# A change to a kernel

A Trainium2 kernel in raw Bass. Each change is traced through the code before it is run; then its result is given, and at the end why.

## The inputs

From the reference program:

~~~python
D_MODEL = 1024
BATCH = 1
SEQ = 256
DEPTH = 2
CHUNK = 64
Q_BLOCK = 128
NORM_EPS = 1e-6
NEG_INF = -1e30
N_EVEN = (DEPTH + 1) // 2
N_ODD = DEPTH // 2
RWKV_HEAD_DIM = 64
RWKV_WIDTH = D_MODEL // 2
RWKV_HEADS = RWKV_WIDTH // RWKV_HEAD_DIM
DECAY_LORA = 64
ICLR_LORA = 64
GATE_LORA = 160
RWKV_GN_EPS = 1e-5 * RWKV_HEAD_DIM
RWKV_SPLITS = (RWKV_WIDTH, 2 * RWKV_WIDTH, 3 * RWKV_WIDTH,
               3 * RWKV_WIDTH + DECAY_LORA, 3 * RWKV_WIDTH + DECAY_LORA + ICLR_LORA)
RWKV_COLS = 3 * RWKV_WIDTH + DECAY_LORA + ICLR_LORA + GATE_LORA
S5_WIDTH = D_MODEL - RWKV_WIDTH
S5_GROUP = 16
S5_GROUPS = S5_WIDTH // S5_GROUP
S5_STATE = 64
S5_DT_MIN = 1e-3
S5_DT_MAX = 1e-1
IN_COLS = RWKV_COLS + S5_WIDTH
MIX_WIDTH = RWKV_WIDTH + S5_WIDTH
DIFF_HEAD_DIM = 64
DIFF_V_DIM = 2 * DIFF_HEAD_DIM
DIFF_HEADS = D_MODEL // DIFF_V_DIM
DIFF_WIDTH = DIFF_HEADS * DIFF_V_DIM
MEM_LEN = 256
MEM_HEADS = 4
MEM_HEAD_DIM = D_MODEL // MEM_HEADS
D_FF = 2816
N_EXPERTS = 8
TOP_K = 2
def setup_inputs(seed=0):
    out = dict(first_inputs(seed))
    for name, value in second_inputs(seed + 1).items():
        if name != "x":
            out[name + "_2"] = value
    return out
def setup_inputs(seed=0):
    import zlib
    import numpy as np
    out = dict(_drawn_inputs(seed))
    spreads = {}
    factors = {'norm_xattn': 4.273,
     'norm_mem': 4.042,
     'xa_q_gain': 4.222,
     'xa_k_gain': 3.902,
     'rw_k_k': 8.0,
     's5_lam_re': 64.0,
     's5_b_glu': 2.932,
     'da_lam_q1': 4.105,
     'norm1_g_2': 5.443,
     'q_norm_g_2': 48.912,
     'k_norm_g_2': 44.296,
     'sg_norm_g_2': 64.0,
     'norm2_g_2': 21.605,
     'moe_b_router': 4.763,
     'sg_b_2': 8.0}
    for name, (base, spread) in spreads.items():
        noise = np.random.default_rng([zlib.crc32(name.encode()), seed]).standard_normal(out[name].shape)
        drawn = base * np.exp(spread * noise) if base else spread * noise
        out[name] = jnp.asarray(drawn.astype(out[name].dtype))
    for name, factor in factors.items():
        out[name] = (out[name] * factor).astype(out[name].dtype)
    return out
~~~

## The kernel

This version passes the check below. Parts that the changes do not touch are left out, as marked.

~~~python
import math
from contextlib import ExitStack
import numpy as np
import concourse.bass as bass
from concourse import mybir
F32 = mybir.dt.float32
F32R = mybir.dt.float32r
I32 = mybir.dt.int32
ALU = mybir.AluOpType
ACT = mybir.ActivationFunctionType
AX = mybir.AxisListType.X
D, S, M, P = 1024, 256, 256, 128
KT = D // P
CH = 256
# ... lines 15 to 20 left out
FF, FFE, NE = 2816, 3584, 8
RING, HALVES = 3, 4
# ... lines 23 to 91 left out
LAYER_W = sum(LAYER_WIDTHS.values())
def offsets(widths):
    at, out = 0, {}
# ... lines 95 to 136 left out
FF_STEPS = FF // CH
# ... lines 138 to 164 left out
class Place:
# ... lines 166 to 178 left out
    def value(self, k, offset=0, scale=1):
        v = (self.n[k] + offset) * scale
        for turn, per, _ in self.loops:
            if per.get(k):
                v = turn * (per[k] * scale) + v
        return v
    def add(self, k, by=1):
        self.n[k] += by
    def step(self, what):
        self.labels.append(what)
        self.add("meet")
        return self.value("meet", scale=3)
def build(nc, small, const, x_t, mem_t, w, out_t):
    ctx = ExitStack()
    with ctx:
# ... lines 194 to 197 left out
        ring = sb("ring", [P, RING, KT * 288])
# ... lines 199 to 212 left out
        def over(name, at, shape, dtype=F32):
# ... lines 214 to 227 left out
        ps = ctx.enter_context(nc.psum_tensor("ps", [P, 8, 512], F32))
        def sm(name, a=0, b=None):
            at, width = SMALL_AT[name]
            return small_sb[:, at + a:at + (width if b is None else b)]
        def lay(l, name, a=0, b=None):
            at, width = LAYER_AT[name]
            at += LAYERS_AT + l * LAYER_W
            return small_sb[:, at + a:at + (width if b is None else b)]
        def cst(name, a=0, b=None):
            at, width = CONST_AT[name]
            return const_sb[:, at + a:at + (width if b is None else b)]
        def slot(i, n=1):
            return arena[:, i:i + n, :].rearrange("p a b -> p (a b)")
        def tiles(ap, n=S):
            return ap.rearrange("p (t n) -> p t n", n=n)
        def flat(t):
            return t[:, :, :].rearrange("p a b -> p (a b)")
        def banks(b, n=1):
            return ps[:, b:b + n, :].rearrange("p a b -> p (a b)")
        def scalars(ap, shape):
            return ap.unsqueeze(2).to_broadcast(shape)
        def repeated(ap, shape):
            return ap.unsqueeze(1).to_broadcast(shape)
        mem_sb = tiles(slot(0, 2))
        aq, ak = tiles(slot(4, 2)), tiles(slot(6, 2))
        av = slot(8, 2).rearrange("p (b n) -> p b n", b=2)
        ae = tiles(slot(10, 2))
        apt = slot(12, 2).rearrange("p (k u n) -> p k u n", k=2, n=P)
        apt4 = slot(12).rearrange("p (k u n) -> p k u n", k=2, n=P)
        bias = tiles(slot(14, 2))
        mem_sq, k_sq, q_sq = tiles(slot(4, 2)), tiles(slot(0, 2)), tiles(slot(14, 2))
        def act_buf(f):
            return tiles(slot(4)[:, (f % 2) * 512:(f % 2) * 512 + 512])
        def silu_buf(f):
            return tiles(slot(5)[:, (f % 2) * 512:(f % 2) * 512 + 512])
        def gate_conv(f):
            return tiles(slot(6)[:, (f % 2) * 512:(f % 2) * 512 + 512])
        def up_conv(f):
            return tiles(slot(7)[:, (f % 2) * 512:(f % 2) * 512 + 512])
        q_root, shift = tiny[:, 32:40], tiny[:, 40:48]
        x_tok = rstd[:, :].rearrange("p (b n) -> p b n", b=2)
        rank_col = route[:, 0:2 * SLOTS].rearrange("p (b s) -> p b s", b=2)
        gate_col = route[:, 32:32 + 2 * SLOTS].rearrange("p (b s) -> p b s", b=2)
        gate_row = route[:, 64:67]
        def raw_piece(n):
            r = n % RAWS
            return ring[:, r, 0:2048] if r < RING else more_raw[:, :]
        def split_piece(n):
            b = n % SPLITS
            if b < 2:
                return [t[:, 2 * b:2 * b + 2, :].rearrange("p a n -> p (a n)") for t in (w_hi, w_lo)]
            return [t[:, b - 2, :] for t in (more_hi, more_lo)]
        def by64(ap):
            return ap.rearrange("p (j n) -> p j n", n=C)
        z12, zg = tiles(slot(0, 3)), tiles(slot(3)[:, 0:3 * S])
        shift_tmp = tiles(slot(4, 3))
        R_, K_, V_, G_, A_, LW_, CL_, KK_ = (slot(i) for i in range(8))
        ar = slot(8, 2).rearrange("p (j n) -> p j n", n=2 * C)
        BE_, KA_, T_, TT_, LT_, MT_, NT_, WT_ = (slot(i) for i in range(10, 18))
        beta, kappa, tri, tri_t = by64(BE_), by64(KA_), by64(T_), by64(TT_)
        neg_lt, m_t, neg_nt, w_t = by64(LT_), by64(MT_), by64(NT_), by64(WT_)
        alpha_tok, beta_tok, kappa_tok, v_tok = by64(K_), by64(BE_), by64(KA_), by64(rstd[:, 0:1024])
        xbuf, uv, tat, ubuf = by64(A_), by64(LW_), by64(CL_), by64(KK_)
        o_t = mix[:, 0:RT, :]
        work = rstd[:, 0:1024]
        state = by64(rstd[:, 1024:1024 + RT * C])
        chunk_decay = tiny[:, 48:64]
        u_t = mix[:, RT:2 * RT, :]
        e_re, e_im = tiles(slot(0, 4)), tiles(slot(4, 4))
        s5b = [tiles(slot(8 + i)) for i in range(8)]
        c_re, c_im = tiles(slot(16)[:, 0:512], 32), tiles(slot(16)[:, 512:1024], 32)
        def s5t(i):
            return tiny[:, 64 + 16 * i:80 + 16 * i]
        x2_hi = over("x2_hi", 0, [P, KT, S], F32R)
        x2_lo = over("x2_lo", 8192, [P, KT, S], F32R)
        qk = tiles(slot(4, 2)[:, 0:5 * S])
        v_tok2 = tiles(slot(5)[:, 256:512], P)
        sv_tok = tiles(slot(5)[:, 512:1024])
        q_r = tiles(slot(6, 2)[:, 0:6 * S])
# ... lines 307 to 313 stand in the diff
        head_root = tiles(rstd[:, S:6 * S])
        sv_root = tiny[:, 6:8]
        q_top, q_shift, q_total = ([tiny[:, 64 + 24 * qb + 8 * i:72 + 24 * qb + 8 * i] for qb in range(2)]
                                   for i in range(3))
        loaded = sem("loaded")
        mem_loaded = sem("mem_loaded")
        arrived = [sem(f"arrived{i}") for i in range(RING)]
        hi_ready = sem("hi_ready")
        lo_ready = sem("lo_ready")
        half_used = sem("half_used")
        chunk_used = sem("chunk_used")
        evacuated = sem("evacuated")
        met = sem("met")
        silu_done = sem("silu_done")
        conv_done = sem("conv_done")
        act_ready = sem("act_ready")
        result_ready = sem("result_ready")
        down_done = sem("down_done")
        squared = sem("squared")
        summed = sem("summed")
        rooted = sem("rooted")
        normed = sem("normed")
        x_high = sem("x_high")
        x_low = sem("x_low")
        mem_squared = sem("mem_squared")
        mem_summed = sem("mem_summed")
        mem_rooted = sem("mem_rooted")
        mem_normed = sem("mem_normed")
        mem_high = sem("mem_high")
        mem_low = sem("mem_low")
        k_squared = sem("k_squared")
        k_summed = sem("k_summed")
        k_rooted = sem("k_rooted")
        k_scaled = sem("k_scaled")
        q_squared = sem("q_squared")
        q_summed = sem("q_summed")
        q_rooted = sem("q_rooted")
        scored = sem("scored")
        shifted = sem("shifted")
        raised = sem("raised")
        probable = sem("probable")
        p_turned = sem("p_turned")
        p_copied = sem("p_copied")
        attended = sem("attended")
        o_high = sem("o_high")
        o_low = sem("o_low")
        heads_squared = sem("heads_squared")
        heads_summed = sem("heads_summed")
        heads_rooted = sem("heads_rooted")
        heads_scaled = sem("heads_scaled")
        heads_turned = sem("heads_turned")
        heads_rotated = sem("heads_rotated")
        pair_scored = sem("pair_scored")
        pair_shifted = sem("pair_shifted")
        pair_raised = sem("pair_raised")
        pair_summed = sem("pair_summed")
        pair_probable = sem("pair_probable")
        pair_turned = sem("pair_turned")
        pair_copied = sem("pair_copied")
        block_attended = sem("block_attended")
        sv_squared = sem("sv_squared")
        sv_normed = sem("sv_normed")
        gating_done = sem("gating_done")
        x2_done = sem("x2_done")
        x2_high = sem("x2_high")
        x2_low = sem("x2_low")
        arena_free = sem("arena_free")
        slots_known = sem("slots_known")
        piece_arrived = [sem(f"piece_arrived{i}") for i in range(RAWS)]
        piece_hi = sem("piece_hi")
        piece_lo = sem("piece_lo")
        piece_used = sem("piece_used")
        gate_silu = sem("gate_silu")
        prod_done = sem("prod_done")
        turned = sem("turned")
        turned_hi = sem("turned_hi")
        turned_lo = sem("turned_lo")
        y_high = sem("y_high")
        y_out = sem("y_out")
        sel_built = sem("sel_built")
        side_done = sem("side_done")
        side_high = sem("side_high")
# ... lines 396 to 401 stand in the diff
            for turn, per, _ in at.loops:
                assert per.get(key, 0) % RING == 0
                if per.get(key):
                    value = turn * (16 * per[key] // RING) + value
            return n % RING, arrived[n % RING], value
        def half_slot(at, half):
            for _, per, _ in at.loops:
                assert per.get("half", 0) % 2 == 0
            return (2 * at.n["half"] + half) % HALVES
        def stream(sp, at, src, width=CH, rows=KT):
# ... lines 412 to 418 stand in the diff
        def stream_columns(sp, at, src, first, last):
            for c in range(first, last, CH):
                stream(sp, at, src[:, c:c + CH])
        def stream_memory(sp, at, l):
            stream_columns(sp, at, w["xa_w_kv"][l], 0, D)
            stream_columns(sp, at, w["xa_w_q"][l], 0, D)
            stream_columns(sp, at, w["xa_w_kv"][l], D, 2 * D)
            stream_columns(sp, at, w["xa_w_o"][l], 0, D)
        def stream_ff(sp, at, gate, up, down):
            for f in range(FF_STEPS):
                stream(sp, at, gate[:, f * CH:(f + 1) * CH])
                stream(sp, at, up[:, f * CH:(f + 1) * CH])
                if f:
                    stream(sp, at, down[(f - 1) * CH:f * CH, :], D, 2)
            stream(sp, at, down[(FF_STEPS - 1) * CH:FF_STEPS * CH, :], D, 2)
        def stream_moe(sp, at):
            moe = w["moe"].rearrange("(e c p) n -> e c p n", c=6 * PER_SLOT, p=P)
            known = None
            def piece(n, g, part):
                e, f = divmod(g, PER_SLOT)
                r = n % RAWS
                if n >= RAWS:
                    sp.wait_ge(piece_lo, n - RAWS + 1)
                if n == RING:
                    sp.wait_ge(arena_free, 1)
                c = 6 * f + part
                src = moe[e, c, :, :] if e < NE else moe[bass.ds(known[e - NE], 1), c, :, :].rearrange(
                    "e p n -> (e p) n")
                sp.dma_start(raw_piece(n), src).then_inc(piece_arrived[r], 16)
            sp.wait_ge(chunk_used, at.n["chunk"])
            for g in range(TURNS):
                if g == NE * PER_SLOT:
                    sp.wait_ge(slots_known, 1)
                    known = [sp.value_load(extra_expert[0:1, i:i + 1], min_val=0, max_val=NE - 1)
                             for i in range(EXTRA)]
                for part in range(4):
                    piece(first_piece(g) + part, g, part)
                if g:
                    for part in range(2):
                        piece(down_piece(g - 1) + part, g - 1, 4 + part)
            for part in range(2):
                piece(down_piece(TURNS - 1) + part, TURNS - 1, 4 + part)
            sp.wait_ge(piece_lo, PIECES)
        def sync_program(sp):
            at = Place()
            sp.dma_start(const_sb[:, :], const).then_inc(loaded, 16)
            sp.dma_start(small_sb[:, :], small).then_inc(loaded, 16)
            sp.dma_start(h[:, :, :], x_t.rearrange("(k p) n -> p k n", p=P)).then_inc(loaded, 16)
            hy = w["hy_w_in"][0]
            stream_columns(sp, at, hy, 0, 3 * RW)
            stream(sp, at, hy[:, 3 * RW:3 * RW + 288], 288)
            stream_columns(sp, at, hy, 3 * RW + 288, 4 * RW + 288)
            stream(sp, at, w["s5_w_glu"][0], RW, 4)
            stream_columns(sp, at, w["hy_w_out"][0], 0, D)
            stream_memory(sp, at, 0)
            stream_ff(sp, at, w["ff_w_gate"][0], w["ff_w_up"][0], w["ff_w_down"][0])
            stream_columns(sp, at, w["da_w_qkv"][0], 0, 3 * D)
            stream_columns(sp, at, w["da_w_o"][0], 0, D)
            stream_memory(sp, at, 1)
            stream_moe(sp, at)
            assert at.n["chunk"] == SECOND, (at.n["chunk"], SECOND)
            for l in range(2):
                for c in (2, 0, 1, 6, 7, 4, 5, 3):
                    stream_columns(sp, at, w["w_in_2"][l], c * CH, (c + 1) * CH)
                stream_columns(sp, at, w["w_out_2"][l], 0, D)
                up = w["ffn_w_up_2"][l]
                stream_ff(sp, at, up[:, 0:FF], up[:, FF:2 * FF], w["ffn_w_down_2"][l])
            sp.wait_ge(result_ready, 1)
            sp.dma_start(out_t.rearrange("(k p) n -> p k n", p=P), h[:, :, :]).then_inc(stored, 16)
            sp.wait_ge(stored, 16)
        mm = nc.tensor.matmul
        def next_chunk(pe, at, k_tiles=KT, width=CH):
            s_, arr, value = chunk_place(at)
            pe.wait_ge(arr, value)
            return ring[:, s_, 0:k_tiles * width].rearrange("p (k n) -> p k n", n=width)
        def used(last, at):
            last.then_inc(chunk_used, 1)
            at.add("chunk")
        def next_half(pe, at, half, width=CH):
            pe.wait_ge(lo_ready, at.value("half", scale=2) + (half + 1))
# ... lines 499 to 510 left out
        def pe_chunk(pe, at, bank, token=False, x=(x_hi, x_lo), ready=None):
# ... lines 512 to 528 left out
        def pe_project(pe, at, n, token=False, ready=None):
            for c in range(n):
                if c >= 4:
                    pe.wait_ge(evacuated, at.value("evac", -3))
# ... lines 533 to 566 left out
        def pe_head_norm(pe, at, sq=mix, table="heads", groups=1, per=1):
# ... lines 568 to 579 left out
        def pe_ff(pe, at):
# ... lines 581 to 595 left out
            def down(f):
                pe.wait_ge(act_ready, at.value("act", 1))
                for half in range(2):
                    ws = next_half(pe, at, half, D)
                    for o in range(KT):
                        cs = slice(o * P, (o + 1) * P)
                        ends = f == FF_STEPS - 1 and half == 1 and o % 2 == 1
# ... lines 603 to 610 left out
            for f in range(1, FF_STEPS):
                gate_up(f)
                down(f - 1)
            down(FF_STEPS - 1)
            at.add("evac", 4)
        def pe_softmax(pe, at, units, unit=lambda u: u):
# ... lines 617 to 633 left out
        def pe_memory(pe, at, l):
# ... lines 635 to 643 left out
            for c in range(4):
                pe.wait_ge(evacuated, at.value("evac", -3))
# ... lines 646 to 649 left out
            for c in range(4):
                pe.wait_ge(evacuated, at.value("evac", -3))
# ... lines 652 to 659 left out
            def scores(hd):
                pe.wait_ge(evacuated, at.value("evac", hd - 3))
# ... lines 662 to 670 left out
            pe.wait_ge(evacuated, at.value("evac"))
# ... lines 672 to 680 left out
            for c in range(4):
                pe.wait_ge(evacuated, at.value("evac", -3))
# ... lines 683 to 692 left out
            pe.wait_ge(evacuated, at.value("evac"))
# ... lines 694 to 896 left out
        def pe_second_mixer(pe, at, l):
            normed_before = 4 * (at.n["norm"] - 1)
            out = {}
            def bank_evacuated(ago):
                pe.wait_ge(evacuated, at.value("evac", 1 - ago))
# ... lines 902 to 968 left out
            def out_half(c, half, ready=None):
                n = 2 * at.n["half"] + 2 * out["ahead"] + half
                pe.wait_ge(lo_ready, n + 1)
# ... lines 972 to 981 left out
                last.then_inc(chunk_used if half else half_used, 1)
# ... lines 983 to 1010 left out
            def free_first(pair):
                if pair == 1:
                    pe.wait_ge(x2_done, 2 * l + 2)
# ... lines 1014 to 1041 left out
        def pe_moe(pe, at):
# ... lines 1043 to 1163 left out
            pe.wait_ge(met, at.step("the experts' sum"))
# ... lines 1165 to 1187 left out
        def copy(o, i, **kw):
            return nc.scalar.activation(o, i, ACT.Copy, **kw)
        def evac_one(eng, at, c, copy_out):
            eng.wait_ge(chunk_used, at.value("chunk", 1))
            copy_out(c, banks(c % 4)).then_inc(evacuated, 1)
# ... lines 1193 to 1204 left out
        def split_hi_half(act, at, half):
            s_, arr, value = chunk_place(at, "fetch")
            if half == 0:
                act.wait_ge(arr, value)
                at.split_chunks.append(at.n["fetch"])
                if at.n["half"] >= 2:
                    act.wait_ge(half_used, at.value("half", -1))
            elif at.n["half"] >= 2:
                act.wait_ge(chunk_used, at.split_chunks[-3] + 1)
# ... lines 1214 to 1221 left out
        def split_lo_half(dve, at, half):
            s_ = at.n["fetch"] % RING
            i = half_slot(at, half)
            dve.wait_ge(hi_ready, at.value("half", scale=2) + (half + 1))
            nc.vector.tensor_tensor(w_lo[:, i, :], ring[:, s_, half * 1024:half * 1024 + 1024], w_hi[:, i, :],
                                    ALU.subtract).then_inc(lo_ready, 1)
# ... lines 1228 to 1233 left out
        def act_project(act, at, n, copy_out=None, ahead=0):
# ... lines 1235 to 1246 left out
        def dve_project(dve, at, n, copy_out=None, ahead=0):
# ... lines 1248 to 1263 left out
        def act_norm(act, at, after=None, ahead=True, split=True):
            n, done = at.n["norm"], at.n["evac"] - 4
            def square(c):
                if after:
                    act.wait_ge(evacuated, done + c + 1)
# ... lines 1269 to 1293 left out
        def act_head_norm(act, at, dim, groups, more=None, into_x=False):
# ... lines 1295 to 1309 left out
        def act_softmax(act, at, scale, units):
# ... lines 1311 to 1322 left out
            copy(slot(12, 2)[:, 0:n], banks(4, 4)[:, 0:n])
            act.drain().then_inc(met, 1)
            act.wait_ge(met, at.step("transposes copied out"))
        def act_memory(act, at, l, ahead):
            n = 4 * l
            def evac(c, into):
                act.wait_ge(chunk_used, at.value("chunk", 1))
                into(c, tiles(ps[:, c, :])).then_inc(evacuated, 1)
                at.add("chunk")
                at.add("evac")
# ... lines 1333 to 1404 left out
        def act_ff(act, at, convolved=False):
            def silu(f):
                if convolved:
                    act.wait_ge(conv_done, at.value("conv", 1))
                    src = gate_conv(f)
                else:
                    act.wait_ge(chunk_used, at.value("chunk", 1))
                    src = tiles(ps[:, 2 * (f % 2), :])
                if f > 1:
                    act.wait_ge(act_ready, at.value("act", -1))
# ... lines 1415 to 1418 left out
            for f in range(1, FF_STEPS):
# ... lines 1420 to 1426 left out
            silu(FF_STEPS - 1)
# ... lines 1428 to 1561 left out
            act.wait_ge(met, at.step("exponentials for lambda"))
            for _ in range(4):
                act_softmax(act, at, 1.0, 4)
                act.drain().then_inc(met, 1)
                act.wait_ge(met, at.step("products with v"))
                act.drain().then_inc(met, 1)
                act.wait_ge(met, at.step("attention output"))
            act_head_norm(act, at, P, 8, into_x=True)
        def act_second_mixer(act, at, l):
            def evac(bank, into):
                act.wait_ge(chunk_used, at.value("chunk", 1))
                into(tiles(ps[:, bank, :])).then_inc(evacuated, 1)
                at.add("chunk")
                at.add("evac")
            def k_v(b):
                activate(head_sq[:, 4, :], b[:, 0, :], ACT.Square).then_inc(heads_squared, 1)
                copy(qk[:, 4, :], b[:, 0, :])
                return copy(v_tok2, tiles(ps[:, 2, S:2 * S], P))
            def queries(c):
                def into(b):
                    activate(head_sq[:, 2 * c:2 * c + 2, :], b, ACT.Square).then_inc(heads_squared, 1)
                    return copy(qk[:, 2 * c:2 * c + 2, :], b)
                return into
            def roots(g):
                act.wait_ge(heads_summed, 3 * l + g + 1)
                o, i = ((head_root[:, 4, :], ps[:, 6, 0:S]) if g == 0 else
                        (head_root[:, 2 * g - 2:2 * g, :], tiles(ps[:, 3 + g, :])))
                act_root(act, o, i, 1.0 / 64, cst("eps")).then_inc(heads_rooted, 1)
            def raise_pair(qb, pair):
                act.wait_ge(pair_shifted, 8 * l + 4 * qb + pair + 1)
                for u in (2 * pair, 2 * pair + 1):
                    last = activate(exps[qb][:, u, :], banks(4, 4)[:, u * S:(u + 1) * S], ACT.Exp, scale=64 ** -0.5,
                                    bias=q_shift[qb][:, u:u + 1])
                last.then_inc(pair_raised, 1)
            def probabilities(pair):
                act.wait_ge(pair_summed, 4 * l + pair + 1)
                for u in (2 * pair, 2 * pair + 1):
                    last = copy(exps[0][:, u, :], exps[0][:, u, :], scale=q_total[0][:, u:u + 1])
                last.then_inc(pair_probable, 1)
            def copy_pairs(qb, to):
                for pair in range(4):
                    act.wait_ge(pair_turned, 8 * l + 4 * qb + pair + 1)
                    copy(exps_t[qb][:, :, 2 * pair:2 * pair + 2, :],
                         ps[:, to[pair], :].rearrange("p (k u n) -> p k u n", k=2, n=P)).then_inc(pair_copied, 1)
            evac(2, k_v)
            split_hi_half(act, at, 0)
            evac(0, queries(0))
            split_hi_half(act, at, 1)
            roots(0)
            split_hi_half(act, at, 0)
            evac(1, queries(1))
            split_hi_half(act, at, 1)
            roots(1)
            split_hi_half(act, at, 0)
            evac(0, lambda b: copy(cc, b))
            split_hi_half(act, at, 1)
            roots(2)
            split_hi_half(act, at, 0)
            evac(1, lambda b: copy(cx, b))
            split_hi_half(act, at, 1)
            split_hi_half(act, at, 0)
            evac(0, lambda b: copy(sv_tok, b))
            split_hi_half(act, at, 1)
            act.wait_ge(sv_squared, l + 1)
            act_root(act, sv_root, sv_root, 1.0 / 256, cst("eps"))
            act.drain()
            for b in range(2):
                last = copy(sv_tok[:, b, :], sv_tok[:, b, :], scale=sv_root[:, b:b + 1])
            last.then_inc(sv_normed, 1)
            for pair in range(4):
                raise_pair(0, pair)
            split_hi_half(act, at, 0)
            evac(1, lambda b: copy(cb, b))
            split_hi_half(act, at, 1)
            for pair in range(4):
                probabilities(pair)
            for pair in range(4):
# ... lines 1639 to 1645 stand in the diff
            copy_pairs(0, (2, 3, 1, 0))
            copy_pairs(1, (6, 7, 2, 3))
            for qb in range(2):
                act.wait_ge(block_attended, 2 * l + qb + 1)
                copy(x2_hi[:, 4:8, qb * P:(qb + 1) * P], tiles(ps[:, 1 - qb, :], P)).then_inc(x2_high, 1)
            split_hi(act, at)
            split_hi(act, at)
            at.add("chunk", 4)
            at.add("evac", 4)
        def act_moe(act, at):
            act.drain().then_inc(met, 1)
            act.wait_ge(met, at.step("normed"))
            def high(n):
                act.wait_ge(piece_arrived[n % RAWS], 16 * (n // RAWS + 1))
                if n >= SPLITS:
                    act.wait_ge(piece_used, n - SPLITS + 1)
                copy(split_piece(n)[0], raw_piece(n)).then_inc(piece_hi, 1)
            def side(which, s, part):
                act.wait_ge(side_done, SIDE_AT[which, s, part])
                if which == "turn":
                    copy(sel_t[:, s % 3, :], ps[:, 7, 0:S])
                    copy(gate_row[:, s % 3:s % 3 + 1], ps[:, 7, S:S + 1]).then_inc(side_free, 1)
                if which == "gather":
                    copy(x_hi[:, 4 * part:4 * part + 4, (s % 2) * P:(s % 2) * P + P],
                         tiles(ps[:, 7, :], P)).then_inc(side_high, 1)
            def gate_to_silu(g):
                act.wait_ge(piece_used, first_piece(g) + 2)
                if g > 1:
                    act.wait_ge(prod_done, g - 1)
                activate(silu[:, g % 2, :], ps[:, g % 2, :], ACT.Silu).then_inc(gate_silu, 1)
            def turned_high(g):
                act.wait_ge(turned, g + 1)
                copy(act_hi[:, g % 2, :, :], tiles(ps[:, 6, :])).then_inc(turned_hi, 1)
            def y_to_high(s):
                act.wait_ge(piece_used, down_piece(PER_SLOT * s + PER_SLOT - 1) + 2)
                if s:
                    act.wait_ge(side_done, SIDE_AT["scatter", s - 1, 3])
                copy(y_hi[:, :], banks(4, 2), scale=gate_row[:, s % 3:s % 3 + 1]).then_inc(y_high, 1)
            high(0)
            high(1)
            act.drain().then_inc(met, 1)
            act.wait_ge(met, at.step("logits, x token-major"))
            copy(rstd[:, :], banks(4, 4))
            act.drain().then_inc(met, 1)
            act.wait_ge(met, at.step("the two largest logits"))
            activate(tiny[:, 100:102], tiny[:, 100:102], ACT.Exp)
            act.drain().then_inc(met, 1)
            act.wait_ge(met, at.step("exponential of their difference, ranks"))
            high(2)
            side("turn", 0, 0)
            side("gather", 0, 0)
            side("gather", 0, 1)
            for g in range(TURNS):
                s, f = divmod(g, PER_SLOT)
                if f == 1 and s + 1 < SLOTS:
                    side("turn", s + 1, 0)
                if f in (2, 3) and s + 1 < SLOTS:
                    side("gather", s + 1, f - 2)
                if f == 1 and s:
                    y_to_high(s - 1)
                n, end = first_piece(g) + 3, min(first_piece(g + 1) + 3, PIECES) if g + 1 < TURNS else PIECES
                for i in range(n, end):
                    high(i)
                    if i == n + 1:
                        if g:
                            turned_high(g - 1)
                        gate_to_silu(g)
            turned_high(TURNS - 1)
            y_to_high(SLOTS - 1)
            act.drain().then_inc(met, 1)
            act.wait_ge(met, at.step("the experts' sum"))
        def scalar_program(act, at):
            act.wait_ge(loaded, 48)
            act_norm(act, at)
            act_project(act, at, 6, lambda c, b: copy(z12[:, 2 * c:2 * c + 2, :], tiles(b)), 2)
            def lora_in(c, b):
                copy(zg[:, 0:2, :], tiles(b))
# ... lines 1723 to 1751 left out
        MUL, ADD, SUB = ALU.mult, ALU.add, ALU.subtract
# ... lines 1753 to 1756 left out
        def dve_norm(dve, at, gain, ahead=True, split=True):
# ... lines 1758 to 1775 left out
        def dve_head_norm(dve, at, src, dst, gain, groups, sq=mix, before=None, after=None):
# ... lines 1777 to 1801 left out
        def residual(dve, at, c, bank=0):
            dve.wait_ge(chunk_used, at.value("chunk", 1))
            nc.vector.tensor_tensor(h[:, 2 * c:2 * c + 2, :], tiles(ps[:, bank + c, :]), h[:, 2 * c:2 * c + 2, :],
                                    ADD).then_inc(evacuated, 1)
            at.add("chunk")
            at.add("evac")
        def dve_softmax(dve, at, biased=None, lam=None):
# ... lines 1809 to 1813 left out
            top, total = tiny[:, 16:24], tiny[:, 24:32]
# ... lines 1815 to 1821 left out
            nc.vector.reduce_sum(total, ae, AX)
            dve.drain()
            nc.vector.reciprocal(total, total)
            dve.drain()
            if lam is not None:
                second = total.rearrange("p (a c b) -> p a c b", c=2, b=2)[:, :, 1, :]
                ts(dve, second, second, lam)
            tt(dve, ae, ae, scalars(total, [P, 8, S]), MUL)
            if lam is not None:
                e4 = slot(10, 2).rearrange("p (a c n) -> p a c n", a=2, c=2)
# ... lines 1832 to 1838 left out
        def dve_memory(dve, at, l, ahead, more):
            n = 4 * l
            top, total = tiny[:, 16:24], tiny[:, 24:32]
# ... lines 1842 to 1855 left out
            def probabilities(hd):
                us = slice(2 * hd, 2 * hd + 2)
                dve.wait_ge(raised, n + hd + 1)
                nc.vector.reduce_sum(total[:, us], ae[:, us, :], AX)
                dve.drain()
                nc.vector.reciprocal(total[:, us], total[:, us])
                dve.drain()
                nc.vector.tensor_tensor(ae[:, us, :], ae[:, us, :], scalars(total[:, us], [P, 2, S]),
# ... lines 1864 to 1915 left out
        def dve_out(dve, at, ahead, more=True):
# ... lines 1917 to 1936 left out
        def dve_step(dve, at, f, taps=None):
# ... lines 1938 to 1944 left out
        def dve_act(dve, at, f, taps=None, between=None):
            up = tiles(ps[:, 2 * (f % 2) + 1, :])
            if taps:
                dve.wait_ge(chunk_used, at.value("chunk", 1))
# ... lines 1949 to 1952 left out
            dve.wait_ge(chunk_used, at.value("chunk", 2))
# ... lines 1954 to 1956 left out
            dve.wait_ge(silu_done, at.value("silu", 1))
# ... lines 1958 to 1965 left out
        def dve_ff(dve, at, taps=None, more=True):
            for f in range(1, FF_STEPS):
                dve_step(dve, at, f, taps=taps)
            dve_act(dve, at, FF_STEPS - 1, taps=taps)
# ... lines 1970 to 1975 left out
            for c in range(4):
                if c < 3:
                    dve.wait_ge(down_done, at.value("down") + c + 1)
                else:
                    dve.wait_ge(chunk_used, at.value("chunk", 1))
                nc.vector.tensor_tensor(h[:, 2 * c:2 * c + 2, :], tiles(ps[:, 4 + c, :]), h[:, 2 * c:2 * c + 2, :],
                                        ADD).then_inc(evacuated, 1)
# ... lines 1983 to 2109 left out
        def dve_s5(dve, at):
# ... lines 2111 to 2146 left out
            w1 = tiles(slot(17)[:, 0:512], 32)
# ... lines 2148 to 2157 left out
            while m < S:
                shape = [P, SP_, m]
                lo, hi = slice(0, m), slice(m, 2 * m)
                t = slot(8, 2).rearrange("p (j n) -> p j n", n=128)[:, :, 0:m]
# ... lines 2162 to 2233 left out
                    nc.vector.tensor_copy(mix[:, 4 * half:4 * half + 4, qb * P:(qb + 1) * P], tiles(banks(0), P))
                    dve.drain().then_inc(met, 1)
                    dve.wait_ge(met, at.step("attention output"))
            dve_head_norm(dve, at, mix, None, lambda t: tiny[:, 5:6], 8, sq=ae)
        def dve_second_mixer(dve, at, l):
            first = at.n["evac"]
            two = [P, 2, S]
            def copied_out(n):
                dve.wait_ge(evacuated, first + n)
            def scale_heads(g):
                dve.wait_ge(heads_rooted, 3 * l + g + 1)
                for t in ((4,), (0, 1), (2, 3))[g]:
                    last = nc.vector.scalar_tensor_tensor(qk[:, t, :], qk[:, t, :], lay(l, "gq" if g else "gk"),
                                                          head_root[:, t, :], MUL, MUL)
                last.then_inc(heads_scaled, 1)
            def rotate(g):
                dve.wait_ge(heads_turned, 3 * l + g + 1)
                ts_ = slice(4, 6) if g == 0 else slice(2 * g - 2, 2 * g)
                upright, turned_ = ((tiles(ps[:, 6, :]), tiles(ps[:, 7, :])) if g == 0 else
                                    (qk[:, ts_, :], tiles(ps[:, 3 + g, :])))
                nc.vector.tensor_tensor(rot[:, ts_, :], turned_, repeated(cst("sin"), two), MUL)
                tt(dve, q_r[:, ts_, :], upright, repeated(cst("cos"), two), MUL)
                nc.vector.tensor_tensor(q_r[:, ts_, :], q_r[:, ts_, :], rot[:, ts_, :], ADD).then_inc(heads_rotated, 1)
            def largest(qb, pair):
                us = slice(2 * pair, 2 * pair + 2)
                dve.wait_ge(pair_scored, 8 * l + 4 * qb + pair + 1)
                nc.vector.reduce_max(q_top[qb][:, us], tiles(ps[:, 4 + pair, :]), AX)
                dve.drain()
                nc.vector.tensor_scalar(q_shift[qb][:, us], q_top[qb][:, us], -(64 ** -0.5), None,
                                        MUL).then_inc(pair_shifted, 1)
            def total(qb, pair):
                us = slice(2 * pair, 2 * pair + 2)
                dve.wait_ge(pair_raised, 8 * l + 4 * qb + pair + 1)
                nc.vector.reduce_sum(q_total[qb][:, us], exps[qb][:, us, :], AX)
                dve.drain()
                last = nc.vector.reciprocal(q_total[qb][:, us], q_total[qb][:, us])
                if qb == 0:
                    last.then_inc(pair_summed, 1)
                else:
                    dve.drain()
                    nc.vector.tensor_tensor(exps[qb][:, us, :], exps[qb][:, us, :], scalars(q_total[qb][:, us], two),
                                            MUL).then_inc(pair_probable, 1)
            def mixed_low(part, src):
                dve.wait_ge(x2_high, 4 * l + part + 1)
                nc.vector.tensor_tensor(x2_lo[:, 2 * part:2 * part + 2, :], src, x2_hi[:, 2 * part:2 * part + 2, :],
                                        SUB).then_inc(x2_low, 1)
            split_lo(dve, at)
            scale_heads(0)
            split_lo_half(dve, at, 0)
            split_lo_half(dve, at, 1)
            scale_heads(1)
            rotate(0)
            split_lo(dve, at)
            scale_heads(2)
            rotate(1)
            split_lo_half(dve, at, 0)
            rotate(2)
            split_lo_half(dve, at, 1)
            copied_out(5)
            tt(dve, cc, cc, cx, MUL)
            dve_conv(dve, c_out, cc, lambda tap, i: lay(l, "cw", 2 * tap + i, 2 * tap + i + 1))
            split_lo_half(dve, at, 0)
            copied_out(6)
            tt(dve, sv_sq, sv_tok, sv_tok, MUL)
            nc.vector.reduce_sum(sv_root, sv_sq, AX).then_inc(sv_squared, 1)
            split_lo_half(dve, at, 1)
            for pair in range(4):
                largest(0, pair)
            for pair in range(4):
                total(0, pair)
            split_lo(dve, at)
            copied_out(7)
            nc.vector.tensor_tensor(c_out, c_out, cb, MUL).then_inc(x2_done, 1)
            dve.wait_ge(gating_done, l + 1)
            for t in range(2):
                nc.vector.scalar_tensor_tensor(tiles(g_out[:, t, :], P), tiles(ps[:, 3, t * S:(t + 1) * S], P),
                                               lay(l, "gsg", t, t + 1),
# ... lines 2311 to 2327 stand in the diff
                nc.vector.tensor_tensor(x2_lo[:, 4:8, cs], tiles(ps[:, 1 - qb, :], P), x2_hi[:, 4:8, cs],
                                        SUB).then_inc(x2_low, 1)
            split_lo(dve, at)
            residual(dve, at, 0, 4)
            split_lo(dve, at)
            residual(dve, at, 1, 4)
            residual(dve, at, 2, 4)
            split_lo(dve, at)
            split_lo_half(dve, at, 0)
            residual(dve, at, 3, 4)
        def dve_moe(dve, at):
            shape = [P, 2, NE]
            def area(i):
                return tiles(tiny[:, 128 + 16 * i:144 + 16 * i], NE)
            def by_block(ap):
                return ap.rearrange("p (b e) -> p b e", b=2)
            logit, worth, first, second = area(0), area(1), area(2), area(3)
            top, mark = tiny[:, 96:98], tiny[:, 98:100]
            diff, p1, p2 = tiny[:, 100:102], tiny[:, 102:104], tiny[:, 104:106]
            chosen, rank, place = (by_block(route[:, 96 + 16 * i:112 + 16 * i]) for i in range(3))
            over_full, count = route[:, 144:152], route[:, 152:160]
            taken = route[:, 160:160 + EXTRA * NE].rearrange("p (i e) -> p i e", i=EXTRA)
            number = route[:, 184:184 + EXTRA]
            picked = by_block(route[:, 192:208])
            def low(n):
                dve.wait_ge(piece_hi, n + 1)
                hi, lo = split_piece(n)
                nc.vector.tensor_tensor(lo, raw_piece(n), hi, SUB).then_inc(piece_lo, 1)
            def take_largest(o, largest):
                nc.vector.reduce_max(largest, logit, AX)
                dve.drain()
                tt(dve, worth, logit, scalars(largest, shape), ALU.is_ge)
                tt(dve, worth, worth, repeated(cst("rev"), shape), MUL)
                nc.vector.reduce_max(mark, worth, AX)
                dve.drain()
                tt(dve, o, worth, scalars(mark, shape), ALU.is_ge)
            def build_selection(s):
                if s > 1:
                    dve.wait_ge(side_done, SIDE_AT["gather", s - 2, 1])
                nc.vector.tensor_scalar(sel[:, s % 2, 0, :], cst("places"), rank_col[:, 0, s:s + 1], None, ALU.is_equal)
                nc.vector.tensor_scalar(sel[:, s % 2, 1, :], cst("places"), rank_col[:, 1, s:s + 1], None,
                                        ALU.is_equal).then_inc(sel_built, 1)
            def side(which, s, part):
                if which == "gather":
                    dve.wait_ge(side_high, 2 * s + part + 1)
                    xs = slice((s % 2) * P, (s % 2) * P + P)
                    nc.vector.tensor_tensor(x_lo[:, 4 * part:4 * part + 4, xs], tiles(ps[:, 7, :], P),
                                            x_hi[:, 4 * part:4 * part + 4, xs], SUB).then_inc(side_free, 1)
                if which == "scatter":
                    dve.wait_ge(side_done, SIDE_AT[which, s, part])
                    nc.vector.tensor_tensor(h[:, 2 * part:2 * part + 2, :], tiles(ps[:, 7, :]),
                                            h[:, 2 * part:2 * part + 2, :], ADD).then_inc(side_free, 1)
            def product(g):
                dve.wait_ge(piece_used, first_piece(g) + 4)
                dve.wait_ge(gate_silu, g + 1)
                if g > 1:
                    dve.wait_ge(turned, g - 1)
                nc.vector.tensor_tensor(prod[:, g % 2, :], silu[:, g % 2, :], ps[:, 2 + g % 2, :],
                                        MUL).then_inc(prod_done, 1)
            def turned_low(g):
                dve.wait_ge(turned_hi, g + 1)
                nc.vector.tensor_tensor(act_lo[:, g % 2, :, :], tiles(ps[:, 6, :]), act_hi[:, g % 2, :, :],
                                        SUB).then_inc(turned_lo, 1)
            def y_to_low(s):
                dve.wait_ge(y_high, s + 1)
                nc.vector.scalar_tensor_tensor(y_lo[:, :], banks(4, 2), gate_row[:, s % 3:s % 3 + 1], y_hi[:, :],
                                               MUL, SUB).then_inc(y_out, 1)
            dve.drain().then_inc(met, 1)
            dve.wait_ge(met, at.step("normed"))
            nc.vector.memset(route[:, :], 0.0)
            low(0)
            dve.drain().then_inc(met, 1)
            dve.wait_ge(met, at.step("logits, x token-major"))
            tt(dve, logit, tiles(ps[:, 0, 0:2 * NE], NE), repeated(sm("b_router"), shape), ADD)
            take_largest(first, top)
            stt(dve, logit, first, -BIG, logit, MUL, ADD)
            take_largest(second, diff)
# ... lines 2405 to 2470 left out
            dve.wait_ge(met, at.step("the experts' sum"))
# ... lines 2472 to 2547 left out
~~~

## The check

Each version is built for the chip and then run in the instruction-level simulator with its race detector on. The run must end, and the outputs must be finite and agree with the reference within bounds. A version can fail by a data race, a semaphore race, a deadlock, NaN or inf, wrong values, a read of memory that it has not written, or a refusal by the build. The simulator fills memory that was never written with NaN and refuses most reads of bytes that still belong to an earlier tile.

## Change 1, to the kernel above

~~~diff
--- before.py
+++ after.py
@@ -307,7 +307,7 @@
         head_sq = tiles(slot(8, 2)[:, 0:5 * S])
         rot = tiles(slot(10, 2)[:, 0:6 * S])
         cc, cx = tiles(slot(12)[:, 0:512]), tiles(slot(12)[:, 512:1024])
-        cb, su = tiles(slot(13)[:, 0:512]), tiles(slot(13)[:, 512:1024])
+        cb = tiles(slot(13)[:, 0:512])
         exps = [tiles(slot(14 + 2 * qb, 2)) for qb in range(2)]
         exps_t = [slot(8 + 2 * qb, 2).rearrange("p (k u n) -> p k u n", k=2, n=P) for qb in range(2)]
         c_out, g_out, sv_sq = mix[:, 0:2, :], mix[:, 2:4, :], mix[:, 4:6, :]
@@ -396,6 +396,7 @@
         side_free = sem("side_free")
         stored = sem("stored")
         SECOND = 14 + 16 + 3 * FF_STEPS + 16 + 16
+        RAW_CHUNKS = (6, 9, SECOND + 2, SECOND + 12 + 3 * FF_STEPS + 2)
         def chunk_place(at, key="chunk"):
             n = at.n[key]
             value = 16 * (n // RING + 1)
@@ -412,7 +413,11 @@
             n = at.n["chunk"]
             s_, arr, _ = chunk_place(at)
             if n >= RING:
-                sp.wait_ge(chunk_used, at.value("chunk", 1 - RING))
+                m = n - RING
+                if m in RAW_CHUNKS:
+                    sp.wait_ge(chunk_used, m + 1)
+                else:
+                    sp.wait_ge(lo_ready, 2 * (m + 1 - sum(r < m for r in RAW_CHUNKS)))
             dst = ring[:, s_, 0:rows * width].rearrange("p (k n) -> p k n", n=width)
             sp.dma_start(dst, src.rearrange("(k p) n -> p k n", p=P)).then_inc(arr, 16)
             at.add("chunk")
@@ -1639,7 +1644,8 @@
                 raise_pair(1, pair)
             act.wait_ge(x2_done, 2 * l + 1)
             copy(x2_hi[:, 0:2, :], c_out).then_inc(x2_high, 1)
-            evac(0, lambda b: copy(su, b))
+            at.add("chunk")
+            at.add("evac")
             act.wait_ge(x2_done, 2 * l + 2)
             copy(x2_hi[:, 2:4, :], g_out).then_inc(x2_high, 1)
             split_hi(act, at)
@@ -2311,17 +2317,18 @@
                                                repeated(lay(l, "sgb", t * P, (t + 1) * P), [P, 2, P]), MUL, ADD)
             for pair in range(4):
                 largest(1, pair)
+            at.add("chunk", 7)
+            at.add("evac", 7)
+            dve.wait_ge(chunk_used, at.value("chunk", 1))
+            nc.vector.tensor_tensor(g_out, tiles(ps[:, 0, :]), g_out, MUL).then_inc(evacuated, 1)
+            dve.drain().then_inc(x2_done, 1)
+            at.add("chunk")
+            at.add("evac")
             mixed_low(0, c_out)
-            total(1, 0)
-            total(1, 1)
-            copied_out(8)
-            nc.vector.tensor_tensor(g_out, g_out, su, MUL).then_inc(x2_done, 1)
-            total(1, 2)
             mixed_low(1, g_out)
-            total(1, 3)
+            for pair in range(4):
+                total(1, pair)
             split_lo(dve, at)
-            at.add("chunk", 8)
-            at.add("evac", 8)
             for qb in range(2):
                 dve.wait_ge(x2_high, 4 * l + 2 + qb + 1)
                 cs = slice(qb * P, (qb + 1) * P)
~~~

### Trace

1. The diff, hunk by hunk.
   - `cb` stays in slot 13, columns 0 to 511. `su` (columns 512 to 1023) is dropped.
   - `RAW_CHUNKS` is added. SECOND = 14+16+33+16+16 = 95, so it is (6, 9, 97, 142).
   - In `stream`, ring reuse of chunk m = n-3 waits on `chunk_used` for m in that tuple, otherwise on `lo_ready`.
   - ACT's `evac(0, ... su ...)` becomes two count additions.
   - DVE now reads bank 0 itself, increments `evacuated`, increments `x2_done` from a drain, and then runs both `mixed_low` calls and all four `total(1, pair)`. The counts move as 7, then 1.

2. Who reads a ring slot holding a split chunk? ACT makes `w_hi` from it. DVE subtracts in `split_lo_half`, reading `ring[:, s_, half * 1024:...]` and `w_hi`, after `hi_ready` for that half, then increments `lo_ready`. PE's `next_half` and `out_half` wait on `lo_ready` for split halves. So two low halves finished implies that the high reads and low reads of the slot are finished. PE may still be computing, but from `w_hi`/`w_lo`, whose reuse stays under ACT's `half_used` and `chunk_used` waits.

3. Values. n=3: m=0, wait lo_ready >= 2. n=8: m=5, wait 12. n=9: m=6 is raw, wait chunk_used >= 7. n=10: m=7, one raw before it, wait 2*(8-1)=14; chunk 7 is the seventh split chunk, so 14 is right. n=12: m=9 raw, chunk_used >= 10. n=13: m=10, 2*(11-2)=18, the ninth split chunk. At n=95, m=92: 2*(93-2)=182. At n=100, m=97 raw. At n=101, m=98: 2*(99-3)=192. The last, n=184, m=181: 2*(182-4)=356.

4. Are the four raw entries the real ones? Chunk 6 is the 288-wide one and 9 is `s5_w_glu` with 4 rows of 512. Chunks 97 and 142 are the third of `w_in_2` in each layer, holding the second query columns. An entry that is really split would make later waits two too low and let DMA overwrite a slot being read.

5. A partial test from the printed mixer. DVE's last `split_lo_half(dve, at, 0)` precedes `residual(dve, at, 3, 4)`, which needs relative chunk 11 used; splits run two chunks ahead, so that half belongs to 13. Counting back through eleven items, the second is chunk 4 and the first is chunk 3. On ACT, the nine splits run 3 to 11 if 12 is left to the next norm. Then the interleaving of chunk 5's halves around `evac(0, ... cc ...)` (chunk 3) fits reuse two split chunks back, while chunk 3 fits chunk 0. Both counts admit chunk 2 as raw. The PE lines that settle this are left out; nothing printed contradicts the tuple.

6. Can two DMAs in flight now share one `arrived` semaphore ambiguously? The waiter for a split chunk is ACT at half 0. A refill follows `lo_ready`, hence follows that passed wait, and the earlier transfer had reached its full 16. PE waits on `arrived` in `next_chunk`; the refill of a raw chunk's slot still follows its `chunk_used`. Per-slot semaphores stay unambiguous.

7. Experts. `sp.wait_ge(chunk_used, at.n["chunk"])` still empties the ring before pieces enter, and `sp.wait_ge(piece_lo, PIECES)` precedes chunk 95. The lo_ready waits for m=92 to 94 are by then met. Low halves precede chunk completion, so the new condition is never later than the old one: no new cycle on SP.

8. The moved gate product. `at.add("chunk", 7)` then `at.value("chunk", 1)` waits for base+8, the use of the eighth chunk, exactly what ACT's evac(0) waited for. The source `tiles(ps[:, 0, :])` is [P,2,256], as is `g_out`. One PSUM input and one SBUF input is legal on VectorE; the output is SBUF.

9. Is `g_out` settled when read? It is written by `scalar_tensor_tensor`, then four `largest(1, pair)` follow, each with `dve.drain()`. Afterwards `dve.drain().then_inc(x2_done, 1)` orders the product before ACT's copy and before `mixed_low(1, g_out)`. The Trainium skill's VectorE page warns that a same-engine read after write needs this; the drain supplies it.

10. `evacuated` now has ACT's seventh increment and DVE's eighth. Could they swap? DVE earlier executed `copied_out(7)`, so the seventh is in before the eighth. ACT has no further increment in this mixer; the residual ones come from DVE. PE's waits meet the same numbers with the bank really read.

11. Bank 0: `chunk_used` rides on PE's last matmul, so PE has finished. The next writer is transposed pair 3 of block 0 (`copy_pairs(0, (2, 3, 1, 0))`). `free_first` is partly left out, but pair 1 waits `x2_done` 2l+2, which now follows the bank 0 read, and PE issues pair 3 later. Bank 3 reads by gating precede the same mark.

12. Deadlock? DVE waits for relative chunk 7 before any `total(1, ...)`. Might PE need block 1 probabilities first? In the old order `copied_out(8)` came before `total(1, 2)`, so at most pairs 0 and 1 were ahead. Block 1 transposes follow block 0's pair 3, which reuses bank 0 after chunk 7. PE also needs low halves of chunk 7: DVE's fifth split item, already before `copied_out(7)`. PE needs scores for block 1, freed by `raise_pair(0)`, before `largest(1)`. No cycle appears.

13. ACT: it raises block 1, waits 2l+1, copies `c_out`, waits 2l+2, copies `g_out`. DVE gives both marks before waiting on `x2_high` in `mixed_low`. The first `mixed_low` waits for ACT's first copy, which needs `pair_shifted` from `largest(1)`, already issued. It closes.

14. `pair_probable` is raised by ACT for block 0 and DVE for block 1. DVE's `total(1, pair)` waits `pair_raised`, which ACT issues after all `probabilities`; moving totals later keeps that order.

15. Counts: ACT adds one chunk and one evac, DVE 7+1, so `residual` and the next norm see the old values. `first` was captured at entry. `su` has no remaining printed reader.

16. Weighing: no fault is met on the printed lines. The riskiest new access is the SP refill of a ring slot, closed by `.then_inc(lo_ready, 1)` on the last reader of the slot, provided the raw tuple is right. The bank 0 read closes with `dve.wait_ge(chunk_used, at.value("chunk", 1))`. The forecast is a pass, with residual doubt on chunks 97 and 142.

Verdict before the run: it passes the check (chance of passing: 83 in 100).

### Result

The version failed with a data race.

~~~text
RaceCondition: Single-core race (core 0)
READ(ring) without proper synchronization with prior op WRITE(ring) that updates arrived2 to 528, but this READ only waited on arrived2 >= 512. The prior op is SDMA packets on HWDGE queue of SP (qSPDynamicHW) engines 0,1,2,3,4,5,6,7,8,9,10,11,12,13,14,15 (#563 on engine 0).
Prior Instruction I-1719 :  SP DMACopy wait:S[lo_ready]>=188 out=[dt.float32@ring_set+4608:[[6912, 128], [256, 8], [1, 256]]] in=[dt.float32@w_in_2_set+1536:[[2048, 128], [262144, 8], [1, 256]]] queue=qSPDynamicHW mode=Copy oob_is_err=True cce_op=AluOpType.bypass single_packet=False ant_dge_precooked=True  update:S[arrived2]+=16
Current Instruction I-15714 :  PE Matmult wait:S[normed]>=25 out=[dt.float32@ps_set+1024:[[4096, 128], [1, 256]]] in=[dt.float32@mix_set:[[2048, 128], [1, 256]], dt.float32@ring_set+4608:[[6912, 128], [1, 128]]] start_tensor_calc=True stop_tensor_calc=False tile_size=(128, 128) tile_position=(0, 0) 
~~~

## Trying a fix

The message's PE Matmult reads slot 2 (`ring`+4608) after `arrived2` >= 512. The unordered SP write raises it to 528. 512 is 16*(95//3+1), so PE reads chunk 95 straight from the ring; 528 is chunk 98, and source column 1536 is c = 6, fourth in the `w_in_2` order. For m = 95, `stream` computes 2*(96-2) = 188, the SP line's `lo_ready` wait. Chunk 95 is raw, so that count proves nothing about PE's read. `RAW_CHUNKS` names `SECOND + 2` instead of `SECOND`; its second-layer entry repeats the slip, 142 for 140. The refill needs the `chunk_used` wait, and later counts must subtract the right chunk. The split order likely makes chunk 97 split, with two pre-splits in the left-out norm. Correcting the tuple supplies both.

~~~diff
--- before.py
+++ after.py
@@ -397,5 +397,5 @@
         stored = sem("stored")
         SECOND = 14 + 16 + 3 * FF_STEPS + 16 + 16
-        RAW_CHUNKS = (6, 9, SECOND + 2, SECOND + 12 + 3 * FF_STEPS + 2)
+        RAW_CHUNKS = (6, 9, SECOND, SECOND + 12 + 3 * FF_STEPS)
         def chunk_place(at, key="chunk"):
             n = at.n[key]
~~~

Chunk 98 now waits for `chunk_used` >= 96, after PE's last read of raw chunk 95; chunk 143 likewise waits for 141. Chunks 96 and 97 give `lo_ready` waits of 188 and 190, matching their split positions. Later counts from chunk 98 stay unchanged. The doubt is whether chunk 97 is also raw, since its PE lines are left out, or whether the moved gate product hides another fault. The matching split interleaving favours a pass. Chance of passing: 88 in 100.

The patched version passed the check.

The run confirms the corrected tuple, though not each entry alone, and the patched version was not run on a chip. It cures the fault and keeps the change whole. The forecast's "Later counts from chunk 98 stay unchanged" is false: m = 140 goes from `lo_ready` 276 to `chunk_used` 141, m = 141 from 278 to 276, and m = 142 from `chunk_used` 143 to `lo_ready` 278. The two pre-splits were guessed at left-out lines.

## Why change 1 failed

The rule is in the code: a split chunk's slot is last read by the subtraction that signals `lo_ready`, while a raw chunk's last reader is PE, which signals `chunk_used`. Before the change, every refill waited for `chunk_used`, which covered both kinds. In the failing version, the 93 split chunks before the raw one gave 186, and chunk 96 supplied the other two.

A chip would be exposed too. Per the Trainium skill's overview, engines synchronize only through semaphores, so the DMA may overwrite weights still being read (not run).

The trace in hindsight. The trace's forecast of a pass was wrong. Step 5 failed: it took chunk 2 as raw because two counts "admit" it, though they admit chunk 0 equally. Step 16 then rested on "provided the raw tuple is right".

Printed lines favour chunk 0. The split of half 1 waits for `at.split_chunks[-3] + 1`, the split chunk two back. ACT's first split, relative chunk 3 by step 5's count, is wrapped around `evac(0, queries(0))`, which is chunk 1. That fits raw 0. Under raw 2 the wait would be for chunk 0, already evacuated by `evac(2, k_v)`. `normed_before` in `pe_second_mixer` also hints at a product taken straight from the normed input.

Step 4 named the harm only for a split chunk listed as raw, not for a raw chunk missing from the list. Step 6 is false for the unlisted raw chunk, whose refill does not follow its `chunk_used`. The reason in step 7, that low halves precede chunk completion, fails there also: that chunk has no low halves, and those that meet its wait come from the next chunk. The formula in step 3 was evaluated correctly for the tuple as written; its label of chunk 97 as raw was the error, and step 4 accepted 97 and 142 without deriving either.

To carry over. When buffer reuse moves from a consumer's semaphore to one that only some chunks increment, derive each exception from who reads that chunk, and test the hypothesis that an unlisted chunk is the raw one by computing whose increments meet its wait.
